# A change to a kernel

A Trainium2 kernel in raw Bass. Each change is traced through the code before it is run; then its result is given, and at the end why.

## The inputs

From the reference program:

~~~python
D_MODEL = 1024
BATCH = 1
SEQ = 256
DEPTH = 2
HEAD_DIM = 64
SB_HEADS = 8
SWA_HEADS = 8
SWA_KV_HEADS = 2
WINDOW = 128
BLOCK = 128
D_FF = 4 * D_MODEL
ROPE_THETA = 10000.0
NORM_EPS = 1e-6
N_BRANCHES = 2
SB_WIDTH = SB_HEADS * HEAD_DIM
SWA_Q_WIDTH = SWA_HEADS * HEAD_DIM
SWA_KV_WIDTH = SWA_KV_HEADS * HEAD_DIM
IN_WIDTH = 3 * SB_WIDTH + SWA_Q_WIDTH + 2 * SWA_KV_WIDTH + N_BRANCHES * D_MODEL
MEM_LEN = 256
D_FF_2 = 2816
LN_EPS = 1e-5
RMS_EPS = 1e-6
DEEPNORM_ALPHA = (2 * DEPTH) ** 0.25
DEEPNORM_BETA = (8 * DEPTH) ** -0.25
Q_BLOCK = 128
NEG_INF = -1e30
N_BRANCHES_2 = 4
GMLP_CHUNK = 128
GMLP_GROUPS = 4
GMLP_WIDTH = 512
GMLP_GROUP_DIM = GMLP_WIDTH // GMLP_GROUPS
CONV_WIDTH = 512
CONV_K = 3
MLA_HEADS = 8
MLA_Q_RANK = 256
MLA_KV_RANK = 128
MLA_NOPE = 64
MLA_ROPE = 32
MLA_V = 64
NSA_HEADS = 8
NSA_KV_GROUPS = 2
NSA_HPG = NSA_HEADS // NSA_KV_GROUPS
NSA_DIM = 64
NSA_KV_WIDTH = NSA_KV_GROUPS * NSA_DIM
CMP_BLOCK = 32
CMP_STRIDE = 16
SLC_BLOCK = 64
def setup_inputs(seed=0):
    out = dict(first_inputs(seed))
    for name, value in second_inputs(seed + 1).items():
        if name != "x":
            out[name + "_2"] = value
    return out
def setup_inputs(seed=0):
    import zlib
    import numpy as np
    out = dict(_drawn_inputs(seed))
    spreads = {}
    factors = {'mix_norm_g': 3.95,
     'q_norm_g': 8.0,
     'k_norm_g': 8.0,
     'sinks': 5.729,
     'ln1_b_2': 3.581,
     'b_in_2': 7.899,
     'gmlp_ln_g_2': 8.0,
     'gmlp_ln_b_2': 23.205,
     'gmlp_bs_2': 8.0,
     'mla_qnorm_g_2': 8.0,
     'mla_kvnorm_g_2': 8.0,
     'nsa_pe_k_2': 64.0,
     'nsa_pe_v_2': 8.0,
     'ln2_b_2': 3.739,
     'ln3_b_2': 3.887,
     'ln4_b_2': 3.761}
    for name, (base, spread) in spreads.items():
        noise = np.random.default_rng([zlib.crc32(name.encode()), seed]).standard_normal(out[name].shape)
        drawn = base * np.exp(spread * noise) if base else spread * noise
        out[name] = __import__('jax').numpy.asarray(drawn.astype(out[name].dtype))
    for name, factor in factors.items():
        out[name] = (out[name] * factor).astype(out[name].dtype)
    return out
~~~

## The kernel

This version passes the check below. Parts that the changes do not touch are left out, as marked.

~~~python
from contextlib import ExitStack
import concourse.bass as bass
from concourse import mybir
F32 = mybir.dt.float32
F32R = mybir.dt.float32r
BF16 = mybir.dt.bfloat16
ALU = mybir.AluOpType
ACT = mybir.ActivationFunctionType
AX = mybir.AxisListType.X
P = 128
DEPTH = 2
SEQ = 256
NT = SEQ // P
D = 1024
# ... lines 15 to 45 left out
        self.blocks, self.at = [], {}
# ... lines 47 to 53 left out
        self.at[key] = (len(self.widths) - 1, self.widths[-1], n)
# ... lines 55 to 158 left out
        self.sem, self.total, self.per_layer, self.made, self.base, self.all = sem, 0, 0, 0, 0, 0
# ... lines 160 to 162 left out
    def at(self, layer, k):
        return self.sem, self.base + layer * self.per_layer + k
    def last(self, layer):
        return self.at(layer, self.made)
    def one(self):
        self.made += 1
        self.all += 1
        return self.sem, 1
# ... lines 171 to 174 left out
    def add(self, key, bank=None):
# ... lines 176 to 183 left out
        self.core, self.pe, self.l, self.j, self.seen, self.seen_high = core, pe, l, j, set(), set()
# ... lines 185 to 205 left out
class Core:
    def __init__(self, nc, ctx, counts):
        self.rotated = None
        self.roots_tried = 0
        self.nc, self.ctx, self.counts, self.flags = nc, ctx, counts, {}
        def sb(name, shape, dtype=F32):
            return ctx.enter_context(nc.sbuf_tensor(name, shape, dtype))
        self.sb = sb
        self.psum = ctx.enter_context(nc.psum_tensor("psum", [P, 8, HALF], F32))
        self.x = sb("x", [P, NT, D])
        self.xs = sb("xs", [P, NT, D])
        self.xT = sb("xT", [P, KD, 2, SEQ], F32R)
        self.xT_high, self.xT_low = self.xT[:, :, 0, :], self.xT[:, :, 1, :]
        self.w_high = sb("w_high", [P, SPLITS, PIECE], F32R)
        room = SEQ * 4 * 32 + PAGES * 4096 + SLOTS * PIECE * 4
        first = nc.sbuf_base + -nc.sbuf_base % 32
        sb("stretch", [P, room // 4 + 8])
        def placed(name, shape, dtype, offset):
            return nc.alloc_sbuf_tensor_at(name, shape, dtype, offset=first + offset)
        self.wide = placed("gates", [P, 32, SEQ], F32, 0)
        self.arena = placed("pages", [P, PAGES, 1024], F32, SEQ * 4 * 32)
        self.rounded = placed("rounded_pages", [P, PAGES, 1024], F32R, SEQ * 4 * 32)
        self.hidden = {
            KF1: [placed(f"hidden_1_{i}", [P, KF1, SEQ], F32R, i * KF1 * SEQ * 4) for i in range(2)],
            KF2: [placed(f"hidden_2_{i}", [P, KF2, SEQ], F32R, i * KF2 * SEQ * 4) for i in range(2)],
        }
        self.ring = placed("ring", [P, SLOTS, PIECE], F32, SEQ * 4 * 32 + PAGES * 4096)
        self.w_low = placed("w_low", [P, SLOTS, PIECE], F32R, SEQ * 4 * 32 + PAGES * 4096)
# ... lines 234 to 240 stand in the diff
        self.stats = sb("stats", [P, NT, 2, 6])
        self.mv = sb("mv", [P, NT, 2])
        self.rstd = sb("rstd", [P, NT, 2])
        self.mx = sb("mx", [P, NT, 8])
        self.nmx = sb("nmx", [P, NT, 8])
        self.rsum = sb("rsum", [P, NT, 8])
        self.all_heads_sums = sb("all_heads_sums", [P, NT, 8])
        self.fac = sb("fac", [P, NT, 8])
        self.rows_1 = sb("rows_1", [P, DEPTH, 2 * HD + 8])
        self.cols_2 = sb("cols_2", [P, 53 + 12 + 64])
        self.rope_cmp = self.page(9)[0:16, 896:1024].rearrange("p (x d) -> p x d", x=2)
        self.vcmp = self.page(9)[0:16, 768:896]
        self.cmp_valid = sb("cmp_valid", [P, NT])
        self.idle = sb("idle", [P, 3])
        self.eps = sb("eps", [P, 3])
        self.kcmp = sb("kcmp", [P, P])
        self.kcmpT = sb("kcmpT", [P, 32])
        self.head_rows = sb("head_rows", [P, 8 + P])
        self.branch_gates = sb("branch_gates", [P, NT, 24])
    def page(self, n, count=1):
        return self.arena[:, n, :] if count == 1 else self.arena[:, n:n + count, :].rearrange("p n w -> p (n w)")
    def rounded_page(self, n, count=1):
        return self.rounded[:, n:n + count, :].rearrange("p n (k s) -> p (n k) s", s=SEQ)
    def flag(self, name):
        if name not in self.flags:
            self.flags[name] = Flag(self.ctx.enter_context(self.nc.semaphore(name)))
        return self.flags[name]
# ... lines 268 to 291 left out
    def split_weights(self, eng, who, upto):
        w = self.weights
        end = min(w.first_split[self.section] + upto + 1, len(w.splits))
        for q in range(w.next_split[who], end):
# ... lines 296 to 303 left out
            else:
                eng.wait_ge(self.flag("w_rounded").sem, q + 1)
                eng.tensor_tensor(self.w_low[:, piece % SLOTS, 0:width], raw, high.bitcast(F32), ALU.subtract
# ... lines 307 to 344 left out
        _, b, use = banks.groups[key]
# ... lines 346 to 451 left out
    def gemm_beside(self, pe, l, stream, banks, group, act, kn, tile):
        self.take_bank(pe, l, banks, group)
        out = self.bank(banks, group)
        for pair in range(0, kn, 2):
            for k in (pair, pair + 1):
                act(k)
                pe.matmul(out, self.rounded_weight(pe, stream, (tile[0], tile[1], k), P),
                          self.xT[:, k, :, :].rearrange("p x s -> p (x s)"), start=(k == 0), stop=False,
                          skip_group_check=True)
            for k in (pair, pair + 1):
                low = self.weight(pe, l, stream, (tile[0], tile[1], k))[1]
                m = pe.matmul(out[:, 0:SEQ], low, self.xT_high[:, k, :], start=False, stop=(k == kn - 1),
                              skip_group_check=True)
# ... lines 465 to 473 left out
    def low_hidden(self, pool, l, kf, tiles, done):
        whole = self.attn_pT[:, :, :].rearrange("p a (b w) -> p (a b) w", w=tiles * SEQ)
        for n in range(2, kf // tiles):
            high, low = (x[:, tiles * n:tiles * (n + 1), :].rearrange("p k s -> p (k s)") for x in self.hidden[kf])
            pool.wait_ge(*self.flag("hidden_rounded").at(l, done + n - 1))
            pool.tensor_tensor(low, whole[:, n % (4 // tiles), :], high.bitcast(F32), ALU.subtract
                               ).then_inc(*self.flag("hidden").one())
    def hidden_parts(self, pe, l, kf, tiles, done, first):
        seen = set()
        def parts(k, t):
            if k // tiles not in seen:
# ... lines 485 to 488 left out
                else:
                    pe.wait_ge(*self.flag("hidden").at(l, done + k // tiles - 1))
# ... lines 491 to 599 left out
    def norm_rest(self, dve, l, j, t, h):
        key = ("norm", j, t, h)
        dve.wait_ge(*self.flag("turned_act").at(l, self.turns[key][1]["act"]))
        dve.tensor_tensor(self.turned_part(self.xT_low, t, h), self.turned_bank(t, h),
                          self.turned_part(self.xT_high, t, h).bitcast(F32), ALU.subtract
# ... lines 605 to 634 left out
        flag = self.flag("turned")
        m.then_inc(*flag.one())
        assert flag.base + flag.all == flag.at(self.section % DEPTH if layer is None else layer, self.turns[key][0])[1], key
    def part_out(self, eng, l, who, key, bank, high, low):
# ... lines 639 to 642 left out
        else:
            eng.wait_ge(*self.flag("turned_act").at(l, self.turns[key][1]["act"]))
            eng.tensor_tensor(low, self.psum[:, bank, :], high.bitcast(F32), ALU.subtract
                              ).then_inc(*self.read_out("dve", key))
    def tile_out(self, eng, l, who, key, bank, t, high, low):
# ... lines 648 to 652 left out
        else:
            eng.wait_ge(*self.flag("turned_act").at(l, self.turns[key][1]["act"]))
            eng.tensor_tensor(low, turned, high.bitcast(F32), ALU.subtract).then_inc(*self.read_out("dve", key))
    def part(self, eng, l, who, whole, high, low, scale=1.0):
# ... lines 657 to 659 left out
        else:
            eng.wait_ge(*self.flag("part_rounded").at(l, self.flag("part_split").made + 1))
            eng.scalar_tensor_tensor(low, whole, scale, high.bitcast(F32), ALU.mult, ALU.subtract
                                     ).then_inc(*self.flag("part_split").one())
    def parts_in_turn(self, pe, l, pair, done):
        seen = set()
        def read(k, t):
            if k // 2 not in seen:
                seen.add(k // 2)
                pe.wait_ge(*self.flag("part_split").at(l, done + k // 2 + 1))
# ... lines 670 to 675 left out
    def scores(self, pe, l, u):
# ... lines 677 to 679 left out
        bank = self.psum[:, 4 + u % 2, :]
# ... lines 681 to 685 left out
        if started:
            pe.matmul(region, self.identb[:, :], mask[:, 0:len(heads) * w], start=True, stop=False,
                      skip_group_check=True)
        if a["all_heads"]:
            for j in range(len(heads) // 2):
                m = pe.matmul(bank[:, 2 * w * j:2 * w * (j + 1)], *a["qk"](j, t), start=False, stop=True,
                              skip_group_check=True)
        for i, h in enumerate([] if a["all_heads"] else heads):
            parts = a["qk"](h, t)
            for q, k in parts:
                m = pe.matmul(bank[:, i * w:(i + 1) * w], q, k, start=not started, stop=True,
                              skip_group_check=True)
                started = True
        if late:
            m = pe.matmul(region.rearrange("p (h w) -> p h w", w=w)[:, :, P:w], self.identb[:, :],
                          self.masks[:, 0, 0:len(heads) * P], start=False, stop=True, skip_group_check=True)
        m.then_inc(*self.flag("scored").one())
    def scores_of_two(self, pe, l, u):
        both = [(self.psum[:, 4 + x % 2, :], *self.units[x]) for x in (u, u + 1)]
# ... lines 705 to 712 left out
        for bank, _, _, heads in both:
# ... lines 714 to 717 left out
            pe.matmul(masked, self.identb[:, :], mask, start=True, stop=False, skip_group_check=True)
        for i in range(len(heads)):
            for bank, _, _, heads in both:
                (q, k), = a["qk"](heads[i], t)
                m = pe.matmul(bank[:, i * w:(i + 1) * w], q, k, start=False, stop=True, skip_group_check=True)
# ... lines 723 to 735 left out
    def values(self, pe, l, u):
# ... lines 737 to 740 left out
        if a["all_heads"]:
            pe.matmul(self.psum[:, 7, :], self.attn_pT[:, u % 2, 0:P], a["v"], start=True, stop=True
# ... lines 743 to 747 left out
        for i, h in enumerate(heads):
            for kt in range(tiles):
                c = i * tiles + kt
                for q in range(0, P, 64 if dv == 64 else P):
                    rows = slice(q, q + (64 if dv == 64 else P))
                    m = pe.matmul(self.psum[rows, 7, h * dv:(h + 1) * dv],
                                  self.attn_pT[0:n, u % 2, c * P + rows.start:c * P + rows.stop], a["v"](h, kt),
# ... lines 755 to 820 left out
    def vector_steps(self, dve, l, us, names, finishes):
        def maximum(u):
# ... lines 823 to 830 left out
            if a["all_heads"]:
# ... lines 832 to 834 left out
                dve.tensor_tensor(less, src, self.spread(self.mx[:, t, hs], w), ALU.subtract
# ... lines 836 to 846 left out
        def copy(u):
# ... lines 848 to 858 left out
            dve.tensor_copy(self.attn_pT[0:n, u % 2, 0:cols], self.psum[0:n, 6, 0:cols]
# ... lines 860 to 913 left out
        _, b, use = banks.groups[key]
# ... lines 915 to 923 left out
        if self.rotated is not None:
            self.settle(dve, l, self.rotated)
        self.rotated = signal
        dve.tensor_tensor(a, v, self.over_heads(table[:, 0, 0:width], heads), ALU.mult).then_inc(*step.one())
        dve.tensor_tensor(b[:, :, 0:half], v[:, :, half:width],
                          self.over_heads(table[:, 1, 0:half], heads), ALU.mult).then_inc(*step.one())
        dve.tensor_tensor(b[:, :, half:width], v[:, :, 0:half],
                          self.over_heads(table[:, 1, half:width], heads), ALU.mult).then_inc(*step.one())
        self.settle(dve, l, "dve_step")
        dve.tensor_tensor(v, a, b, ALU.add).then_inc(*(step if signal is None else self.flag(signal)).one())
def norm_turns(j):
    return [(("norm", j, t, h), ("act", "dve")) for t in range(NT) for h in range(2)]
def crossed(stationary, moving):
    if not isinstance(stationary, tuple):
        return [(stationary, moving)]
    (sh, sl), (mh, ml) = stationary, moving
    return [(sh, mh), (sh, ml), (sl, mh)]
def opening(c, io, block):
    @block.sync
    def _(sp):
        sp.dma_start(c.x[:, 0, :], io["x_in"][:, 0, :]).then_inc(c.flag("x_in0").sem, 16)
        sp.dma_start(c.ident[:, :], io["ident"]).then_inc(c.flag("ident_in").sem, 16)
    @block.gpsimd
    def _(pool):
        pool.dma_start(c.page(16), io["gains_1"][0:1, :].to_broadcast([P, D])).then_inc(c.flag("gain_in").sem, 16)
        pool.dma_start(c.x[:, 1, :], io["x_in"][:, 1, :]).then_inc(c.flag("x_in1").sem, 16)
        c.wait_landed(pool, 1)
        pool.dma_start(c.rows_1[:, :, :].rearrange("p l w -> p (l w)"),
# ... lines 952 to 958 stand in the diff
    @block.vector
    def _(dve):
        dve.memset(c.idle[:, :], 0.0).then_inc(c.flag("idle_set").sem, 1)
        for i, eps in enumerate((RMS_EPS, LN_EPS, 4 * LN_EPS)):
            dve.memset(c.eps[:, i:i + 1], eps).then_inc(c.flag("eps_set").sem, 1)
def block_1(c, io, block, stream):
    banks, BOTH = Banks(), ("act", "dve")
    for key in ("swq", "swkv"):
        for t in range(NT):
            banks.add((key, t))
    for key, first, end in (("sbq", 0, 2), ("sbk", 0, 2), ("sbv", 0, 2), ("gate", 0, 10), ("ysb", 0, 2), ("gate", 10, 11), ("ysb", 2, 3),
                            ("gate", 11, 12), ("ysb", 3, 4), ("gate", 12, 16), ("ysw", 0, 4)):
        for n in range(first, end):
            banks.add((key, n))
    for key, n in (("out", 0), ("up", 32), ("down", 0)):
        for i in range(n):
            if i not in (2, 3):
                banks.add(("upt", i) if i < 2 else (key, i))
        if not n:
            for t in range(NT):
                for i in range(2):
                    banks.add((key, t, i))
    c.turn_plan(norm_turns(0)
                + [("osb0", BOTH), ("osb1", BOTH), ("swq0", ("dve",)), ("swq1", ("act",)), ("swk", ("dve",))]
                + [("osw0", BOTH), ("osw1", BOTH)]
                + norm_turns(1) + [("first0", BOTH), ("first1", BOTH)])
    swq = c.page(0).rearrange("p (t w) -> p t w", t=NT)
    swkv = c.page(1)[:, 0:512].rearrange("p (t w) -> p t w", t=NT)
    swkT = c.page(1)[:, 512:768]
    sbv = c.page(2).rearrange("p (t w) -> p t w", t=NT)
    sbqT = c.page(3).rearrange("p (k s) -> p k s", s=SEQ)
    sbkT = c.page(4).rearrange("p (k s) -> p k s", s=SEQ)
    swqT = c.page(5).rearrange("p (k s) -> p k s", s=SEQ)
    tmp = c.page(6, 2).rearrange("p (n w) -> p n w", n=4)
    osb = c.page(8).rearrange("p (t w) -> p t w", t=NT)
    osw = c.page(9).rearrange("p (t w) -> p t w", t=NT)
    osbT = c.rounded_page(10), c.rounded_page(14)
    oswT = c.rounded_page(11), c.rounded_page(15)
    merged = c.page(12, 2).rearrange("p (k s) -> p k s", s=SEQ)
# ... lines 998 to 1003 stand in the diff
    first = c.page(8).rearrange("p (t w) -> p t w", t=NT)
    window = {
        "name": "swa", "all_heads": False, "heads": 8, "scale": HD ** -0.5, "dv": HD, "step": 2,
        "sink": lambda: c.rows_1[:, c.section, 2 * HD:2 * HD + 8],
        "width": lambda t: P * (t + 1),
        "mask": lambda t: c.masks[:, 0, :] if t == 0 else c.masks[:, 1, :], "mask_late": False,
        "qk": lambda h, t: [(swqT[HD * (h % 2):HD * (h % 2 + 1), h // 2, t * P:(t + 1) * P],
                             swkT[HD * (h % 2):HD * (h % 2 + 1), 0:P * (t + 1)])],
        "v": lambda h, kt: swkv[:, kt, P + HD * (h % 2):P + HD * (h % 2 + 1)],
    }
    c.unit_list([window])
    def added(t, n):
        _, b, use = banks.groups["down", t, n]
        return c.flag(f"drained{b}").at(DEPTH - 1, use + 1)
    @block.tensor
    def _(pe):
        pe.wait_ge(c.flag("ident_in").sem, 16)
        def entry(t):
            waits = [added(t, n) for n in range(2)]
            def turn(h):
                for wait in waits:
                    pe.wait_ge(*wait)
                for i in range(4):
                    m = pe.transpose(c.psum[:, 4 + 2 * t + h, i * P:(i + 1) * P],
                                     c.x[:, t, (4 * h + i) * P:(4 * h + i + 1) * P], c.ident[:, :])
                m.then_inc(c.flag("entry_turned").sem, 1)
            return turn
        for l in c.layers(1):
            def turn(j, t, l=l):
                return lambda h: c.norm_turn(pe, l, j, t, h, c.xs)
            if l == 0:
                for h in range(2):
                    turn(0, 0)(h)
            c.turn_later = turn(0, 1)
            xT = xTf = c.input_parts(pe, l, 0)
            c.gemm_first(pe, l, stream, banks, "swq", xT, 512)
            c.gemm_tokens(pe, l, stream, banks, "swkv", xT, KD, 256)
            for key in ("sbq", "sbk"):
                for n in range(2):
                    c.gemm_features(pe, l, stream, banks, key, (key, n), xTf, KD, [(key, 2 * n), (key, 2 * n + 1)])
            c.gemm_tokens(pe, l, stream, banks, "sbv", xT, KD, 512)
            def logits(h):
                heads = [(c.psum[:, 4 + x % 2, :], slice(HD * (x % 2), HD * (x % 2 + 1)), x // 2) for x in (h, h + 1)]
# ... lines 1047 to 1053 stand in the diff
                if h >= 2:
                    pe.wait_ge(*c.flag("sb_weighed").at(l, h))
                for z, _, _ in heads:
                    pe.matmul(z[:, 0:P], c.identb[:, :], c.masks[:, 3, 0:P], start=True, stop=False,
                              skip_group_check=True)
                    pe.matmul(z[:, SEQ:SEQ + P], c.identb[:, :], c.masks[:, 3, 0:P], start=False, stop=False,
                              skip_group_check=True)
                for z, r, k in heads:
                    pe.matmul(z[:, 0:SEQ], sbkT[r, k, 0:P], sbqT[r, k, :], start=False, stop=True,
                              skip_group_check=True)
                for z, r, k in heads:
# ... lines 1065 to 1076 stand in the diff
                if h == 0:
                    for t in range(NT):
                        c.wait_drained(pe, l, banks, ("sbv", t))
                for out, first, k, start, stop in ((6, 0, 0, True, True), (7, P, 0, True, False),
                                                   (7, SEQ, 1, False, True)):
                    for q in range(0, P, 64):
                        m = pe.matmul(c.psum[q:q + 64, out, o], sbw[:, h % 2, first + q:first + q + 64], sbv[:, k, o],
                                      start=start, stop=stop)
                m.then_inc(*c.flag("sb_valued").one())
            def gate(n):
                c.gemm_beside(pe, l, stream, banks, ("gate", n), xTf, KD, ("gate", n))
            for h in range(0, 8, 2):
                logits(h)
                if h:
# ... lines 1091 to 1098 stand in the diff
            gate(8)
            pe.wait_ge(*c.flag("osb_ready").at(l, 2))
            for i in range(2):
                c.turn_bank(pe, f"osb{i}", [
                    (c.psum[:, 4 + i, j * SEQ + t * P:j * SEQ + (t + 1) * P],
                     osb[:, t, (2 * i + j) * P:(2 * i + j + 1) * P]) for j in range(2) for t in range(NT)])
            pe.wait_ge(*c.flag("roped").at(l, 2))
            for i in range(2):
                c.turn_bank(pe, f"swq{i}", [
                    (c.psum[:, 6 + i, j * SEQ + t * P:j * SEQ + (t + 1) * P],
                     swq[:, t, (2 * i + j) * P:(2 * i + j + 1) * P]) for j in range(2) for t in range(NT)])
            gate(9)
            c.wait_read_out(pe, l, "osb0", "osb1")
            c.turn_bank(pe, "swk", [(c.psum[:, 4, t * P:(t + 1) * P], swkv[:, t, 0:P]) for t in range(NT)])
            def branch_sb(n):
                c.gemm_features(pe, l, stream, banks, "ysb", ("ysb", n), c.two(osbT), 4,
                                [("ysb", 2 * n), ("ysb", 2 * n + 1)])
            branch_sb(0)
            c.wait_read_out(pe, l, "swq0", "swq1", "swk")
            c.attend_tensor_by_two(pe, l, ("swa",), lambda i: [gate(n) if key == "gate" else branch_sb(n)
                                                        for key, n in BESIDE_SWA.get(i, [])])
            gate(14)
            pe.wait_ge(*c.flag("o_drained").at(l, 2))
            for i in range(2):
                c.turn_bank(pe, f"osw{i}", [
                    (c.psum[:, 4 + i, j * SEQ + t * P:j * SEQ + (t + 1) * P],
                     osw[:, t, (2 * i + j) * P:(2 * i + j + 1) * P]) for j in range(2) for t in range(NT)])
            gate(15)
# ... lines 1127 to 1134 left out
            for n in range(2, 16):
                if n == 5:
                    pe.wait_ge(*c.flag("first_whole").at(l, 2))
# ... lines 1138 to 1151 left out
    def _(act):
        for l in c.layers(1):
# ... lines 1154 to 1164 left out
                        c.wait_drained(act, l - 1, banks, ("down", t, n))
            def mixed(t):
                for n in range(2):
                    c.wait_drained(act, l, banks, ("out", t, n))
            c.norm_scalar(act, l, 0, c.eps[:, 0:1], split, -1, entered)
            split(c.piece_after["swq"] + AHEAD - 1)
            for t in range(NT):
                act.activation(swq[:, t, :], c.filled(act, l, banks, ("swq", t)), ACT.Copy
                               ).then_inc(*c.drained(banks, ("swq", t)))
            after("swq")
            split(c.piece_after["swkv"] + AHEAD - 1)
            for t in range(NT):
                act.activation(swkv[:, t, :], c.filled(act, l, banks, ("swkv", t))[:, 0:256], ACT.Copy
                               ).then_inc(*c.drained(banks, ("swkv", t)))
            after("swkv")
            after(("sbq", 0))
            after(("sbq", 1))
            for n in range(2):
                act.activation(sbkT[:, 2 * n:2 * n + 2, :].rearrange("p k s -> p (k s)"),
                               c.filled(act, l, banks, ("sbk", n)), ACT.Copy
                               ).then_inc(*c.drained(banks, ("sbk", n)))
                after(("sbk", n))
            c.root(act, l, c.rsum[:, :, :])
            c.root(act, l, c.fac[:, :, 0:2])
            split(c.piece_after["sbv"] + AHEAD - 1)
            for t in range(NT):
                act.activation(sbv[:, t, :], c.filled(act, l, banks, ("sbv", t)), ACT.Copy
                               ).then_inc(*c.drained(banks, ("sbv", t)))
            def softplus(h):
                act.wait_ge(*c.flag("sb_logits").at(l, h + 1))
                if h >= 2:
                    act.wait_ge(*c.flag("sb_kept").at(l, h - 1))
                act.activation(soft[:, h % 2, 0:SEQ + P], c.psum[:, 4 + h % 2, 0:SEQ + P], ACT.Softplus
                               ).then_inc(*c.flag("sb_soft").one())
            def weigh(h):
                act.wait_ge(*c.flag("sb_summed").at(l, h + 1))
                if h >= 2:
                    act.wait_ge(*c.flag("sb_valued").at(l, h - 1))
                act.activation(sbw[:, h % 2, 0:SEQ + P], c.psum[:, 4 + h % 2, 0:SEQ + P], ACT.Exp
                               ).then_inc(*c.flag("sb_weighed").one())
            def gate(n):
                c.wait_drained(act, l, banks, ("gate", n))
                act.activation(gates[:, n, :], gates[:, n, :], ACT.Tanh, scale=0.5).then_inc(*c.flag("gate_ready").one())
            for h in range(0, 8, 2):
                for x in (h, h + 1):
                    softplus(x)
                if h:
                    after(("gate", h - 1))
                    gate(h - 1)
                else:
                    after("sbv")
                for x in (h, h + 1):
                    weigh(x)
                after(("gate", h))
                gate(h)
            after(("gate", 8))
            gate(7)
            for i in range(2):
                c.part_out(act, l, "act", f"osb{i}", 4 + i, *(x[:, 2 * i:2 * i + 2, :] for x in osbT))
            c.turned(act, l, "swq1")
            act.activation(swqT[:, 2:4, :].rearrange("p k s -> p (k s)"), c.psum[:, 7, :], ACT.Copy
                           ).then_inc(*c.read_out("act", "swq1"))
            gate(8)
# ... lines 1228 to 1252 left out
            def round_hidden(n):
                act.wait_ge(*c.flag("hidden_whole").at(l, n - 1))
                act.activation(c.hidden[KF1][0][:, 2 * n:2 * n + 2, :].rearrange("p k s -> p (k s)"),
                               c.attn_pT[:, n % 2, :], ACT.Copy).then_inc(*c.flag("hidden_rounded").one())
# ... lines 1257 to 1282 left out
    def _(dve):
# ... lines 1284 to 1292 left out
        for l in c.layers(1):
# ... lines 1294 to 1297 left out
            def window_heads():
# ... lines 1299 to 1316 left out
                for i, (src, width, heads, ss, gain) in enumerate(((swq, 512, 8, c.rsum, 0), (swkv, P, 2, c.fac, HD))):
# ... lines 1318 to 1326 left out
                        yield
                    for t in range(NT):
                        c.settle(dve, l, "dve_step")
                        c.rotate(dve, l, src[:, t, 0:width].rearrange("p (h d) -> p h d", d=HD), heads, HD, c.rope[:, t, 0:2, :],
                                 tmp[:, 2, 0:width], tmp[:, 3, 0:width], "roped" if t == NT - 1 else None)
                        yield
            c.norm_vector(dve, l, 0, c.x, c.xs,
                          first_rows if l == 0 else lambda t, n: add("down", l - 1, t, n), gain, None, split, -1,
                          lambda: dve.wait_ge(*c.flag("gain_in").at(l, 16)))
            side = window_heads()
            for key in ("swq", "swkv"):
                after(key)
            next(side)
            for n in range(2):
                dve.tensor_scalar(sbqT[:, 2 * n:2 * n + 2, :].rearrange("p k s -> p (k s)"),
                                  c.filled(dve, l, banks, ("sbq", n)), HD ** -0.5, None, ALU.mult
                                  ).then_inc(*c.drained(banks, ("sbq", n)))
                after(("sbq", n))
                next(side)
            for n in range(2):
                after(("sbk", n))
                next(side)
            next(side)
            split(c.piece_after["sbv"] + AHEAD - 1)
            def gate(n):
                c.halves_added(dve, l, banks, ("gate", n), gates[:, n, :])
            for h in range(0, 8, 2):
                for x in (h, h + 1):
# ... lines 1355 to 1363 stand in the diff
                else:
                    after("sbv")
                next(side, None)
                gate(h)
                after(("gate", h))
                next(side, None)
            gate(7)
            for _ in side:
                pass
            c.settle(dve, l, "dve_step")
            dve.wait_ge(*c.flag("sb_valued").at(l, 8))
            for t in range(NT):
                dve.tensor_copy(osb[:, t, :], c.psum[:, 6 + t, :]).then_inc(*c.flag("osb_ready").one())
            gate(8)
            after(("gate", 8))
            for i in range(2):
                c.part_out(dve, l, "dve", f"osb{i}", 4 + i, *(x[:, 2 * i:2 * i + 2, :] for x in osbT))
            c.turned(dve, l, "swq0")
            dve.tensor_copy(swqT[:, 0:2, :].rearrange("p k s -> p (k s)"), c.psum[:, 6, :]
                            ).then_inc(*c.read_out("dve", "swq0"))
            after(("gate", 9))
            c.turned(dve, l, "swk")
            dve.tensor_copy(swkT, c.psum[:, 4, 0:SEQ]).then_inc(*c.read_out("dve", "swk"))
            gate(9)
            def finish(t):
                dve.wait_ge(*c.flag("sink_exp").at(l, t + 1))
                dve.tensor_tensor(c.fac[:, t, :], c.fac[:, t, :], c.rsum[:, t, :], ALU.add).then_inc(*step.one())
                c.settle(dve, l, "dve_step")
# ... lines 1392 to 1434 left out
            c.norm_vector(dve, l, 1, c.x, c.xs, lambda t, n: add("out", l, t, n), gain, None, split, ahead,
                          lambda: dve.wait_ge(*c.flag("gain_in").at(l, 32)))
            split(ahead + SPLITS)
            for n in range(16):
                if n < 2:
                    c.wait_drained(dve, l, banks, ("upt", n))
                    dve.tensor_tensor(first[:, n, :], c.attn_p[:, n, :], c.attn_p[:, n, :], ALU.mult
                                      ).then_inc(*c.flag("first_whole").one())
# ... lines 1443 to 1445 left out
                dve.wait_ge(*(c.flag("hidden").at(l, n - 3) if n >= 4 else c.flag("first_whole").at(l, n - 1)))
                for i in (2 * n, 2 * n + 1):
# ... lines 1448 to 1450 left out
                    sum_, whole = c.attn_p[:, n % 2, cut], c.attn_pT[:, n % 2, cut]
                    dve.scalar_tensor_tensor(whole, sum_, 0.0, sum_, ALU.max, ALU.mult
                                             ).then_inc(*c.flag("hidden_whole" if i % 2 else "dve_step").one())
                    split(c.piece_after["up", i] + AHEAD)
                if n == 5:
                    for i in range(2):
                        c.part_out(dve, l, "dve", f"first{i}", 4 + i,
                                   *(x[:, 2 * i:2 * i + 2, :] for x in c.hidden[KF1]))
            split(c.piece_after["down"] + 2)
        def entry_rest(t, h):
            dve.wait_ge(c.flag("entry_high").sem, 2 * t + h + 1)
            dve.tensor_tensor(c.turned_part(c.xT_low, t, h), c.turned_bank(t, h),
                              c.turned_part(c.xT_high, t, h).bitcast(F32), ALU.subtract
                              ).then_inc(c.flag("entry_low").sem, 1)
        add("down", DEPTH - 1, 0, 0)
        split(c.piece_after["down"] + 3)
        add("down", DEPTH - 1, 0, 1)
        entry_rest(0, 0)
        add("down", DEPTH - 1, 1, 0)
        add("down", DEPTH - 1, 1, 1)
        entry_rest(0, 1)
        split(c.piece_after["down"] + 4)
        entry_rest(1, 0)
        entry_rest(1, 1)
        split(c.piece_after["down"] + SPLITS)
    @block.gpsimd
    def _(pool):
        def load_gain(l, j):
            pool.dma_start(gain, io["gains_1"][2 * l + j:2 * l + j + 1, :].to_broadcast([P, D])
                           ).then_inc(c.flag("gain_in").sem, 16)
        for l in c.layers(1):
# ... lines 1482 to 1487 stand in the diff
                m = merged[:, 2 * n:2 * n + 2, :].rearrange("p k s -> p (k s)")
                c.wait_drained(pool, l, banks, ("ysb", n))
                c.wait_drained(pool, l, banks, ("ysw", n))
                pool.tensor_tensor(m, m, tmp[:, n, :], ALU.add).then_inc(*c.flag("merged").one())
            c.low_hidden(pool, l, KF1, 2, 0)
    c.x_added = {(t, n): added(t, n) for t in range(NT) for n in range(2)}
    @block.sync
    def _(sp):
        for l in c.layers(1):
            c.load_weights(sp, io["weights_1"])
C_KVC = 0
C_GU = C_KVC + 2
C_CONV = C_GU + 4
C_GATE = C_CONV + 12
C_QN = C_GATE + 32
C_KVN = C_QN + 2
C_TAPS = C_KVN + 1
C_PE = C_TAPS + 12
C_ALL = C_PE + 64
def block_2(c, io, block, stream):
    banks = Banks()
    TOKENS = (("lat", 440), ("nq", 512), ("nkv", 512), ("gv", 512))
    def ffn_groups(f):
        for n in range(KF2):
            if n < 2:
                banks.add((f + "t", n))
            else:
                banks.add((f + "a", n))
# ... lines 1516 to 1582 left out
    gated = c.attn_pT[:, :, :].rearrange("p a (b w) -> p (a b) w", w=SEQ)
# ... lines 1584 to 1619 left out
    def _(pe):
        for l in c.layers(2):
            def turn(j, t, l=l):
                return lambda h: c.norm_turn(pe, l, j, t, h, c.x)
            def ffn(f, xT, done, then):
# ... lines 1625 to 1634 left out
                c.gemm_model(pe, l, stream, banks, f + "d", c.hidden_parts(pe, l, KF2, 1, done, (key,)), KF2, then)
# ... lines 1636 to 1983 left out
    def _(dve):
        for pad in (c.kcmpT, c.kcmp, c.vcmp):
            dve.memset(pad[:, :], 0.0)
        for l in c.layers(2):
# ... lines 1988 to 1993 left out
            def ffn(f, j):
                done = KF2 if f == "f2" else 0
                for n in range(KF2):
                    key = (f + "t", n)
                    if n < 2:
                        dve.wait_ge(*c.flag("silu").at(l, done + n + 1))
# ... lines 2000 to 2004 left out
                    if n >= 6:
                        dve.wait_ge(*c.flag("hidden").at(l, (KF2 - 2 if done else 0) + n - 5))
# ... lines 2007 to 2011 left out
                    dve.wait_ge(*c.flag("silu").at(l, done + n + 1))
# ... lines 2013 to 2114 left out
            def branches():
# ... lines 2116 to 2127 left out
                for t in range(NT):
                    dve.tensor_scalar(gv[:, t, :], gv[:, t, :], c.mv[:, t, 0:1], c.rsum[:, t, 0:1], ALU.subtract, ALU.mult
# ... lines 2130 to 2341 left out
    def _(pool):
# ... lines 2343 to 2346 left out
        pool.dma_start(c.rope_cmp[:, :, :], io["rope_cmp"]).then_inc(few_in.sem, 16)
        pool.dma_start(c.cmp_valid[:, :], io["cmp_valid"]).then_inc(few_in.sem, 16)
        pool.dma_start(c.head_rows[:, :], io["head_rows"]).then_inc(few_in.sem, 16)
        for l in c.layers(2):
# ... lines 2351 to 2354 left out
            load(spatial, io["spatial"][l:l + 1, :, :].rearrange("o p (g t) -> (o p) g t", g=4))
            load(cols[:, :], io["cols_2"][l:l + 1, :, :].rearrange("o p w -> (o p) w"))
            load(spread_rows, io["rows_2"][l:l + 1, 0:1024].to_broadcast([P, 1024]))
            load(spatial_bias, io["rows_2"][l:l + 1, 1024:1536].to_broadcast([P, 512]))
            load(bias_rows, io["bias_2"][l:l + 1, :].to_broadcast([P, 1976]))
# ... lines 2360 to 2364 left out
            def affine(j):
                pool.wait_ge(*c.flag("xn_ready").at(l, 2 * NT * j))
                for i, dst in enumerate((gain, bias)):
                    begin = (2 * j + i) * D
                    pool.dma_start(dst, io["affine"][l:l + 1, begin:begin + D].to_broadcast([P, D])
# ... lines 2370 to 2388 left out
            pool.dma_start(flat(memT), io["mem"]).then_inc(c.flag("mem_loaded").sem, 16)
# ... lines 2390 to 2403 left out
    def _(sp):
        for l in c.layers(2):
            c.load_weights(sp, io["weights_2"])
def program(nc, io, counts=None):
    with ExitStack() as ctx:
# ... lines 2409 to 2412 left out
        with nc.Block() as block:
            opening(c, io, block)
            open_block(c, 1)
            block_1(c, io, block, streams[0])
            close_block(c, 1)
            open_block(c, 2)
            block_2(c, io, block, streams[1])
            close_block(c, 2)
            @block.sync
            def _(sp):
                for i in range(2 * NT):
                    t, cut = i // 2, slice(i % 2 * HALF, (i % 2 + 1) * HALF)
                    sp.wait_ge(c.flag("y_ready").sem, i + 1)
                    sp.dma_start(io["y"][t, :, cut], c.x[:, t, cut]).then_inc(c.flag("stored").sem, 16)
                sp.wait_ge(c.flag("stored").sem, 16 * 2 * NT)
def open_block(c, n):
    c.piece_after, c.piece_now = {}, 0
    for name in SIGNALS[n]:
        c.flag(name).begin(c.counts[n].get(name, 1))
def close_block(c, n):
    got = {name: c.flag(name).all / DEPTH for name in SIGNALS[n]}
    got.update(TRANSFERS[n])
    bad = {k: (v, c.counts[n].get(k, 1)) for k, v in got.items()
           if v not in (c.counts[n].get(k, 1), c.counts[n].get(k, 1) - LESS_AT_LAST[n].get(k, 0) / DEPTH)}
    if bad:
        raise CountError(n, bad, got)
class CountError(Exception):
    pass
LESS_AT_LAST = {1: {}, 2: {"xn_ready": 4, "turned": 4, "turned_act": 4, "turned_dve": 4}}
TRANSFERS = {1: {"gain_in": 32}, 2: {"params": 80, "affine_in": 128, "mem_loaded": 16}}
COMMON = ["gate_ready", "filled", "drained0", "drained1", "drained2", "drained3", "dve_step", "act_step",
# ... lines 2444 to 2450 stand in the diff
                        "m_roped", "mk_ready", "blocks_ready", "compressed", "cmp_roped", "branch_gated"]}
COUNTS = {
    1: {'filled': 72,
         'drained0': 18,
         'drained1': 18,
         'drained2': 18,
         'drained3': 18,
         'dve_step': 66,
         'act_step': 4,
         'var_ready': 2,
         'std_ready': 2,
         'xn_ready': 8,
         'turned': 17,
         'turned_act': 15,
         'turned_dve': 16,
         'scored': 6,
         'max_ready': 6,
         'p_ready': 6,
         'p_turned': 6,
         'pT_ready': 6,
         'valued': 6,
         'o_drained': 2,
         'hidden_rounded': 14,
         'hidden': 14,
         'part_rounded': 4,
         'part_split': 4,
         'roped': 2,
# ... lines 2478 to 2483 stand in the diff
         'osb_ready': 2,
         'merged': 4,
         'hidden_whole': 14,
         'sink_less': 2,
         'sink_exp': 2,
         'gain_in': 32,
         'first_whole': 2,
         'norm_std': 4,
         'mean_ready': 0,
         'gate_ready': 16},
    2: {'filled': 188,
         'drained0': 47,
         'drained1': 47,
         'drained2': 47,
         'drained3': 47,
         'dve_step': 152,
         'act_step': 8,
         'var_ready': 2,
         'std_ready': 2,
         'xn_ready': 16,
         'turned': 38,
         'turned_act': 30,
         'turned_dve': 32,
         'scored': 24,
         'max_ready': 24,
         'p_ready': 24,
         'p_turned': 24,
         'pT_ready': 24,
# ... lines 2512 to 2568 left out
def constants():
# ... lines 2570 to 2584 left out
        both = np.stack([np.hstack([cos, cos]), np.hstack([-sin, sin])], axis=1)
        return np.pad(both, ((0, 0), (0, 0), (0, HD - dim)))
    rope = np.concatenate([table(np.arange(SEQ), HD), table(np.arange(SEQ), 32)], axis=1)
    return {
        "ident": np.eye(P, dtype=f),
        "tails": np.stack([-(q >= k).astype(f), -np.ones((P, P), f)], axis=1),
# ... lines 2591 to 2611 left out
def kernel(**inputs):
# ... lines 2613 to 2623 left out
    io, given = {}, {}
    for name, a in arrays.items():
        given["in_" + name] = a = np.ascontiguousarray(a)
        io[name] = nc.dram_tensor("in_" + name, a.shape, mybir.dt.from_np(a.dtype), kind="ExternalInput").ap()
    io["y"] = nc.dram_tensor("y", (NT, P, D), F32, kind="ExternalOutput").ap()
    program(nc, io)
    r = run_bass_kernel_spmd(nc, [given], core_ids=[0])
    return np.asarray(r.results[0]["y"]).reshape(1, SEQ, D)
~~~

## The check

Each version is built for the chip and then run in the instruction-level simulator with its race detector on. The run must end, and the outputs must be finite and agree with the reference within bounds. A version can fail by a data race, a semaphore race, a deadlock, NaN or inf, wrong values, a read of memory that it has not written, or a refusal by the build. The simulator fills memory that was never written with NaN and refuses most reads of bytes that still belong to an earlier tile.

## Change 1, to the kernel above

~~~diff
--- before.py
+++ after.py
@@ -234,7 +234,7 @@
         self.attn_p = sb("attn_p", [P, 2, HALF])
         self.attn_pT = sb("attn_pT", [P, 2, HALF])
         self.ident = sb("ident", [P, P])
-        self.tails = sb("tails", [P, 2, P])
+        self.tails = sb("tails", [P, 2, P], F32R)
         self.identb = sb("identb", [P, P], BF16)
         self.masks = sb("masks", [P, 4, HALF], BF16)
         self.rope = sb("rope", [P, NT, 4, HD])
@@ -952,7 +952,7 @@
                        io["rows_1"].rearrange("(o l) w -> o (l w)", o=1).to_broadcast([P, DEPTH * (2 * HD + 8)])
                        ).then_inc(c.flag("params_1").sem, 16)
         pool.dma_start(c.rope[:, :, :, :], io["rope"]).then_inc(c.flag("rope_in").sem, 16)
-        pool.dma_start(c.tails[:, :, :], io["tails"]).then_inc(c.flag("tails_in").sem, 16)
+        pool.dma_start(c.attn_pT[:, 0, 0:2 * P].rearrange("p (n w) -> p n w", n=2), io["tails"]).then_inc(c.flag("tails_in").sem, 16)
         pool.dma_start(c.masks[:, :, :], io["masks"]).then_inc(c.flag("masks_in").sem, 16)
         pool.dma_start(c.identb[:, :], io["ident"]).then_inc(c.flag("masks_in").sem, 16)
         pool.wait_ge(c.flag("idle_set").sem, 1)
@@ -998,6 +998,7 @@
     merged_parts = c.rounded_page(3, 2), c.rounded_page(12, 2)
     soft = c.page(14).rearrange("p (n w) -> p n w", n=2)
     kept = c.page(15).rearrange("p (n w) -> p n w", n=2)
+    kept_low, kept_high = (c.rounded[:, n, :].rearrange("p (n w) -> p n w", n=2) for n in (15, 11))
     sbw = c.page(16).rearrange("p (n w) -> p n w", n=2)
     gates = c.wide
     gain = c.page(16)
@@ -1047,7 +1048,7 @@
                 if h == 0:
                     if l == 0:
                         pe.wait_ge(c.flag("masks_in").sem, 32)
-                        pe.wait_ge(c.flag("tails_in").sem, 16)
+                        pe.wait_ge(c.flag("tails_rounded").sem, 1)
                     for key in ("sbq", "sbk"):
                         for n in range(2):
                             c.wait_drained(pe, l, banks, (key, n))
@@ -1065,12 +1066,20 @@
                     pe.matmul(z[:, SEQ:SEQ + P], sbkT[r, k, P:SEQ], sbqT[r, k, P:SEQ], start=False,
                               stop=True, skip_group_check=True).then_inc(*c.flag("sb_logits").one())
             def later_keys(h):
-                z = c.psum[:, 4 + h % 2, :]
-                pe.wait_ge(*c.flag("sb_kept").at(l, h + 1))
-                pe.matmul(z[:, 0:SEQ + P], c.tails[:, 0, :], kept[:, h % 2, 0:SEQ + P], start=False,
-                          stop=True, skip_group_check=True)
-                pe.matmul(z[:, P:SEQ], c.tails[:, 1, :], kept[:, h % 2, SEQ:SEQ + P], start=False,
-                          stop=True, skip_group_check=True).then_inc(*c.flag("sb_summed").one())
+                for x in (h, h + 1):
+                    z = c.psum[:, 4 + x % 2, :]
+                    pe.wait_ge(*c.flag("sb_kept").at(l, x + 1))
+                    pe.matmul(z[:, 0:SEQ + P], c.tails[:, 0, :], kept_high[:, x % 2, 0:SEQ + P], start=False,
+                              stop=False, skip_group_check=True)
+                    pe.matmul(z[:, P:SEQ], c.tails[:, 1, :], kept_high[:, x % 2, SEQ:SEQ + P], start=False,
+                              stop=False, skip_group_check=True)
+                for x in (h, h + 1):
+                    z = c.psum[:, 4 + x % 2, :]
+                    pe.wait_ge(*c.flag("sb_low").at(l, x + 1))
+                    pe.matmul(z[:, 0:SEQ + P], c.tails[:, 0, :], kept_low[:, x % 2, 0:SEQ + P], start=False,
+                              stop=True, skip_group_check=True)
+                    pe.matmul(z[:, P:SEQ], c.tails[:, 1, :], kept_low[:, x % 2, SEQ:SEQ + P], start=False,
+                              stop=True, skip_group_check=True).then_inc(*c.flag("sb_summed").one())
             def sb_values(h):
                 pe.wait_ge(*c.flag("sb_weighed").at(l, h + 1))
                 o = slice(HD * h, HD * (h + 1))
@@ -1091,8 +1100,7 @@
                     for x in (h - 2, h - 1):
                         sb_values(x)
                 gate(h)
-                for x in (h, h + 1):
-                    later_keys(x)
+                later_keys(h)
                 gate(h + 1)
             for x in (6, 7):
                 sb_values(x)
@@ -1355,9 +1363,10 @@
                     dve.wait_ge(*c.flag("sb_soft").at(l, x + 1))
                     if h:
                         dve.wait_ge(*c.flag("sb_summed").at(l, x - 1))
-                    dve.scalar_tensor_tensor(kept[:, x % 2, 0:SEQ + P], c.psum[:, 4 + x % 2, 0:SEQ + P], 0.0,
-                                             soft[:, x % 2, 0:SEQ + P], ALU.max, ALU.max
-                                             ).then_inc(*c.flag("sb_kept").one())
+                    for out, done in ((kept, "sb_whole"), (kept_high, "sb_kept")):
+                        dve.scalar_tensor_tensor(out[:, x % 2, 0:SEQ + P], c.psum[:, 4 + x % 2, 0:SEQ + P], 0.0,
+                                                 soft[:, x % 2, 0:SEQ + P], ALU.max, ALU.max
+                                                 ).then_inc(*c.flag(done).one())
                 if h:
                     gate(h - 1)
                     after(("gate", h - 1))
@@ -1482,6 +1491,15 @@
             if l:
                 pool.wait_ge(*c.flag("xn_ready").at(l, 0))
                 load_gain(l, 0)
+            if l == 0:
+                pool.wait_ge(c.flag("tails_in").sem, 16)
+                pool.tensor_copy(c.tails[:, :, :].rearrange("p n w -> p (n w)"), c.attn_pT[:, 0, 0:2 * P]
+                                 ).then_inc(c.flag("tails_rounded").sem, 1)
+            for x in range(8):
+                pool.wait_ge(*c.flag("sb_whole").at(l, x + 1))
+                pool.wait_ge(*c.flag("sb_kept").at(l, x + 1))
+                pool.tensor_tensor(kept_low[:, x % 2, 0:SEQ + P], kept[:, x % 2, 0:SEQ + P],
+                                   kept_high[:, x % 2, 0:SEQ + P].bitcast(F32), ALU.subtract).then_inc(*c.flag("sb_low").one())
             pool.wait_ge(*c.flag("sb_valued").at(l, 8))
             load_gain(l, 1)
             for n in range(4):
@@ -2444,7 +2462,7 @@
           "var_ready", "std_ready", "norm_std", "mean_ready", "xn_ready", "turned", "turned_act", "turned_dve", "scored", "max_ready",
           "p_ready", "p_turned", "pT_ready", "valued", "o_drained",
           "hidden_rounded", "hidden", "part_rounded", "part_split"]
-SIGNALS = {1: COMMON + ["gain_in", "first_whole", "roped", "sb_logits", "sb_soft", "sb_kept", "sb_summed", "sb_weighed",
+SIGNALS = {1: COMMON + ["gain_in", "first_whole", "roped", "sb_logits", "sb_soft", "sb_kept", "sb_whole", "sb_low", "sb_summed", "sb_weighed",
                         "sb_valued", "osb_ready", "merged", "hidden_whole", "sink_less", "sink_exp"],
            2: COMMON + ["params", "mem_loaded", "affine_in", "pool_step", "silu", "gated", "bias_halved", "merged", "gmlp_normed",
                         "spatial_ready", "spatially_mixed", "gmlp_gated", "half_biased", "convolved", "lat_ready", "n_roped",
@@ -2478,6 +2496,8 @@
          'sb_logits': 8,
          'sb_soft': 8,
          'sb_kept': 8,
+         'sb_whole': 8,
+         'sb_low': 8,
          'sb_summed': 8,
          'sb_weighed': 8,
          'sb_valued': 8,
~~~

### Trace

1. The hunks in order:
 - `tails` becomes F32R at the same size.
 - The tails DMA lands in `attn_pT[:, 0, 0:256]`.
 - `kept_low` and `kept_high` are F32R views of pages 15 and 11; `kept` is the F32 view of page 15.
 - PE waits `tails_rounded` ≥ 1 in place of `tails_in`.
 - `later_keys(h)` now takes two heads, high products then low, on banks 4 and 5.
 - The loop calls it once per pair.
 - DVE issues two `scalar_tensor_tensor` per head, signalling `sb_whole` and `sb_kept`.
 - Pool gains a copy into `tails` and eight subtractions signalling `sb_low`.
 - `SIGNALS` and `COUNTS` gain `sb_whole` and `sb_low` at 8.

2. Tails, first write to first read. Pool issues the DMA with `.then_inc(c.flag("tails_in").sem, 16)`. At l == 0 it waits 16, then copies `attn_pT[:, 0, 0:2 * P]` to `c.tails`, 256 elements on each side, and increments `tails_rounded` by 1. PE waits for that 1 before its first logits. The Trainium skill says a full 16 means all data landed. Every byte of `tails` is thus written under the F32R name by a compute instruction. The values are 0 and -1, so rounding loses nothing.

3. Is `attn_pT` overwritten before Pool copies it, or while it does? The printed block 1 users of it are the sliding-window attention and the hidden tiles. Both come after the stick-breaking loop on PE, which itself waited for `tails_rounded`, and the attention writers wait on PE results. The printed norm calls take `c.x` and `c.xs`; their bodies are partly left out, and nothing printed there touches `attn_pT`. No printed conflict remains.

4. Page 11, used by `kept_high`. Printed owners: `osbT` 10 and 14, `oswT` 11 and 15, `merged` 12 and 13, `tmp` 6 and 7, `osb` 8, `osw` 9, `soft` 14, `sbw` 16. With 32 feature tiles, `hidden_1_1` starts at byte 32768 and is 32768 long, so it covers pages 0 to 7. Page 11 is therefore only `oswT` high. That is written after `osw` is turned, which follows `o_drained`, long after the last `sb_summed`. In layer 1 the new write follows the whole of layer 0's branch products, the same chain that frees page 15 for `kept`.

5. Head 0 by hand. ACT writes `soft[:, 0]` and raises `sb_soft` to 1. DVE computes max(z, 0, soft) into page 15 (`sb_whole` 1), then again into page 11 rounded (`sb_kept` 1). Each takes one PSUM input and one SBUF input, so the single PSUM tensor input rule holds. The second operation reads nothing that the first wrote, so no same-engine read-after-write arises, the hazard that the Trainium skill's VectorE page warns about.

6. Pool at x = 0 waits `sb_whole` ≥ 1 and `sb_kept` ≥ 1, then writes `kept_low[:, 0, 0:384]` over `kept[:, 0, 0:384]` from the same addresses. Does the in-place alias spoil it? Output and first input match element by element with the same 4-byte size, so each element is replaced after it is read. Neither operand is in PSUM, so GpSimd may run it. PE waits `sb_low` ≥ 1 before reading it.

7. PE on bank 4 at x = 0 waits `sb_kept` ≥ 1 and writes. Does the first DVE read of that bank, whose own signal is `sb_whole`, stay ordered before this write? It is issued ahead of the second read on VectorE, which the skill calls strict FIFO, and the increment is on the second. Issue order alone is not completion order, but an instruction of an in-order streaming datapath that has finished all 384 elements follows the earlier one's reads through the same pipe. The writes land later, and Pool waits for those with `sb_whole`. This is the thinnest edge in the change.

8. Reuse of slots at x = 2. DVE waits `sb_summed` ≥ 1. That increment is on the last low product of head 0, issued after head 0's high products; matmuls complete in program order. The low product waited on `sb_low` ≥ 1, so Pool's reads of `kept` and `kept_high` and its write of `kept_low` are finished too. At x = 7 DVE waits `sb_summed` ≥ 6, which is head 5, the last user of slot 1. The wait covers all three buffers.

9. `soft` reuse: `softplus(2)` waits `sb_kept` ≥ 1. Is the first DVE operation's read of `soft` also covered? `softplus(2)` waits `sb_logits` ≥ 3; PE's `logits(2)` waited `sb_weighed` ≥ 2; `weigh(1)` waited `sb_summed` ≥ 2; that followed `sb_low` ≥ 2, and Pool had waited `sb_whole` ≥ 2. The chain closes it without relying on DVE order.

10. Deadlock question: head h's `sb_summed` now comes after PE waits `sb_kept` ≥ h + 2. ACT does both softpluses before any `weigh` of the pair, and DVE does both heads before `gate(h - 1)`. For h = 0 nothing earlier is needed; for h = 6, DVE needs `sb_summed` 5 and 6, both given by `later_keys(4)`. Pool serves x = 0 to 7 in order and only then waits `sb_valued` 8, which needs PE's sums and thus `sb_low` 8 already produced. In layer 1, Pool first passes `xn_ready` for the previous layer and the gain load, and nothing in that waits on `sb_low`. No cycle appears.

11. Accumulation. In each bank the mask matmul has `start=True`, and columns 0 to 383 are all written by logits. The new four products use `start=False`, so they add; 384 columns fit one bank. Both operands of each product are F32R. Heads h and h + 1 sit in banks 4 and 5, so interleaving clears no bits. `weigh` reads after `sb_summed`, meaning all four products.

12. Values: high + low restores `kept` to nearly fp32, and tails are exact, so the sum keeps its accuracy. The second max reads the same unchanged z and `soft`, since PE waits for `sb_kept`. The high part subtracted through `bitcast(F32)` is the one multiplied.

13. Counts: 8 increments of each new flag per layer, 16 in all, divided by DEPTH 2 gives 8, matching `COUNTS`. `tails_rounded` is a plain flag outside `SIGNALS`, as `tails_in` is. `dve_step` is untouched. SBUF does not grow.

14. Weighing: reuse, order, counts and operands close. The riskiest new access is PE writing bank 4 while only `sb_kept` is awaited; it closes on the second DVE read carrying that increment behind the first on one FIFO engine. The in-place Pool write closes on `pool.wait_ge(*c.flag("sb_whole").at(l, x + 1))` and the `sb_kept` wait. The forecast is a pass.

Verdict before the run: it passes the check (chance of passing: 82 in 100).

### Result

The version passed the check.

## Why change 1 passed

A near version failed with a data race:

~~~text
PsumBankConflict: PSUM bank conflict (core 0): PE WRITE(psum) and the earlier DVE READ(psum) both use PSUM bank 4, partitions 0-31, and nothing orders them: the earlier instruction is DVE instruction #59 and engine PE is only synchronized with DVE instructions through #58.
[cut]
~~~

From that version to this one:

~~~diff
--- before.py
+++ after.py
@@ -1202,5 +1202,5 @@
                 act.wait_ge(*c.flag("sb_logits").at(l, h + 1))
                 if h >= 2:
-                    act.wait_ge(*c.flag("sb_whole").at(l, h - 1))
+                    act.wait_ge(*c.flag("sb_kept").at(l, h - 1))
                 act.activation(soft[:, h % 2, 0:SEQ + P], c.psum[:, 4 + h % 2, 0:SEQ + P], ACT.Softplus
                                ).then_inc(*c.flag("sb_soft").one())
@@ -1364,5 +1364,5 @@
                     if h:
                         dve.wait_ge(*c.flag("sb_summed").at(l, x - 1))
-                    for out, done in ((kept_high, "sb_kept"), (kept, "sb_whole")):
+                    for out, done in ((kept, "sb_whole"), (kept_high, "sb_kept")):
                         dve.scalar_tensor_tensor(out[:, x % 2, 0:SEQ + P], c.psum[:, 4 + x % 2, 0:SEQ + P], 0.0,
                                                  soft[:, x % 2, 0:SEQ + P], ALU.max, ALU.max
@@ -1497,6 +1497,6 @@
                                  ).then_inc(c.flag("tails_rounded").sem, 1)
             for x in range(8):
+                pool.wait_ge(*c.flag("sb_whole").at(l, x + 1))
                 pool.wait_ge(*c.flag("sb_kept").at(l, x + 1))
-                pool.wait_ge(*c.flag("sb_whole").at(l, x + 1))
                 pool.tensor_tensor(kept_low[:, x % 2, 0:SEQ + P], kept[:, x % 2, 0:SEQ + P],
                                    kept_high[:, x % 2, 0:SEQ + P].bitcast(F32), ALU.subtract).then_inc(*c.flag("sb_low").one())
~~~

The place most easily broken is PSUM bank 4 in stick-breaking head 0. DVE reads it twice, and PE then adds the high tail products into it after waiting only `sb_kept`. The loop `for out, done in ((kept, "sb_whole"), (kept_high, "sb_kept"))` puts that increment on the second read, so the wait covers both: VectorE's queue is strict FIFO by the Trainium skill's PSUM page, and the checker accepts a wait on the later DVE instruction.

The near version had the pairs reversed. `sb_kept` was then raised by the first read, and PE's write of the high product could meet the second. Its message fits: the earlier access is DVE instruction #59 reading bank 4, while PE "is only synchronized with DVE instructions through #58". Likely #58 is the `kept_high` operation and #59 the `kept` one; the message names no line.

The rule is that a PE write and a DVE read of one bank and quadrant need a wait covering the last read. The skill's PSUM page states it and the message enforces it. The `softplus` wait moved from `sb_whole` to `sb_kept` with the swap, so it still names the second read.

The trace in hindsight. Step 7 decided it: it asked whether PE's wait covers both reads and found "the increment is on the second". Its pipe argument that the first read must be finished is its own inference; the simulator accepts the order, which settles nothing about the chip. Step 3 holds on the printed lines: the attention and hidden uses of `attn_pT` come after the stick-breaking loop, and PE had waited for `tails_rounded` before it. Steps 3 and 4 rested partly on left-out lines, such as the norm bodies and the attention code. Step 9's chain closes: `sb_weighed` 2 needs `sb_summed` 2, `sb_low` 2 and `sb_whole` 2. The pass settles the doubts over page 11 and deadlock for the simulator.

To carry over. When one read of a PSUM bank becomes two on VectorE, check that the wait of the next TensorE writer covers the later read.
